# A change to a kernel

A Trainium2 kernel in Tile. Each change is traced through the code before it is run; then its result is given, and at the end why.

## The inputs

From the reference program:

~~~python
D_MODEL = 1024
BATCH = 1
SEQ = 512
DEPTH = 2
GRID_W = 64
CTX_LEN = 256
N_MOD = 9
D_FF = 2816
EPS = 1e-6
S5_WIDTH = D_MODEL // 2
S5_GROUP = 16
S5_GROUPS = S5_WIDTH // S5_GROUP
S5_STATE = 64
POOL_WINDOWS = (2, 4, 8, 16)
POOL_WIDTH = D_MODEL - S5_WIDTH
POOL_GROUP = POOL_WIDTH // len(POOL_WINDOWS)
EVEN_MIX_WIDTH = S5_WIDTH + POOL_WIDTH
GDN_HEADS = 8
GDN_HEAD_DIM = D_MODEL // GDN_HEADS
GDN_WIDTH = GDN_HEADS * GDN_HEAD_DIM
GDN_CONV = 7
GDN_CHUNK = 64
GDN_IN_WIDTH = 4 * GDN_WIDTH + 4 * GDN_HEADS
N_EVEN = (DEPTH + 1) // 2
N_ODD = DEPTH // 2
kernel_name = 'hybrid_s5_pool_gdn_diffusion_block'
~~~

The reference program's inputs, by name, type and shape:

~~~text
x: float32 [1, 512, 1024]
c: float32 [1, 1024]
ctx: float32 [1, 256, 1024]
c_ctx: float32 [1024]
w_mod: float32 [2, 1024, 9216]
b_mod: float32 [2, 9216]
norm_g: float32 [2, 3, 1024]
ffn1_w13: float32 [2, 1024, 5632]
ffn1_w2: float32 [2, 2816, 1024]
ffn2_w13: float32 [2, 1024, 5632]
ffn2_w2: float32 [2, 2816, 1024]
ev_w_in: float32 [1, 1024, 1024]
s5_lambda_re: float32 [1, 2, 32, 64]
s5_lambda_im: float32 [1, 2, 32, 64]
s5_log_step: float32 [1, 2, 32]
s5_b_re: float32 [1, 32, 64, 16]
s5_b_im: float32 [1, 32, 64, 16]
s5_c_re: float32 [1, 32, 16, 64]
s5_c_im: float32 [1, 32, 16, 64]
s5_d: float32 [1, 512]
s5_w_glu: float32 [1, 512, 512]
s5_b_glu: float32 [1, 512]
pool_w: float32 [1, 4, 128, 128]
pool_scale: float32 [1, 512]
ev_w_out: float32 [1, 1024, 1024]
gdn_w_in: float32 [1, 1024, 4128]
gdn_conv_w: float32 [1, 7, 3072]
gdn_a_log: float32 [1, 2, 8]
gdn_dt_bias: float32 [1, 2, 8]
gdn_norm_g: float32 [1, 128]
gdn_w_out: float32 [1, 1024, 1024]
final_norm_g: float32 [1024]
~~~

## The kernel

This version passes the check below. Parts that the changes do not touch are left out, as marked.

~~~python
from contextlib import ExitStack
from types import SimpleNamespace
import numpy as np
import concourse.bass as bass
import concourse.tile as tile
from concourse import mybir
from concourse._compat import with_exitstack
F32 = mybir.dt.float32
F32R = mybir.dt.float32r
BF16 = mybir.dt.bfloat16
I32 = mybir.dt.int32
AF = mybir.ActivationFunctionType
ALU = mybir.AluOpType
PSUM = bass.MemoryType.PSUM
P = 128
D = 1024
KD = 8
NX = 512
NC = 256
NT = NX + NC
DFF = 2816
NF = DFF // P
EPS = 1e-6
XS = slice(0, NX)
CS = slice(NX, NT)
STREAMS = (XS, CS)
THIRDS = (slice(0, 256), slice(256, 512), CS)
HN = 256
ALL = slice(None)
V_BMOD = 0
V_NG = V_BMOD + 144
V_FG = V_NG + 48
V_BGLU = V_FG + 8
V_PSC = V_BGLU + 4
V_S5D = V_PSC + 4
V_EYE = V_S5D + 4
V_GNG = V_EYE + 16
V_CONV = V_GNG + 1
V_END = V_CONV + 168
NB = 96
NBX = 64
ORDER_F = list(range(NBX, NB)) + list(range(NBX))
ORDER_B = list(range(NB - 1, NBX - 1, -1)) + list(range(NBX - 1, -1, -1))
CH = [[0, 1]] + [list(range(f, f + 4)) for f in range(2, NF, 4)]
_PR = {}
NORM_LEAD = -1
RP = 0.0
MW = 3
MP2 = 2500.0
PSL = 1
NORM_LEAD2 = 5
EB = 1
TP = 200.0
GP1 = 6
GP2 = 100
PB = 3
SQP = 1
# ... lines 58 to 63 stand in the diff
SIDES = {3: ("left", "right"), 4: ("left", "right"), 6: ("right", "left")}
_Z = 1.0
_L = 0.0
class Flow:
    SLACK = {"tensor": 100.0, "scalar": 100.0, "vector": 100.0, "gpsimd": 100.0, "sync": 100.0}
    HOP = {"tensor": 197.0, "scalar": 142.0, "vector": 127.0, "gpsimd": 105.0, "dma": 0.0, "bank": 60.0}
    TABLE = {AF.Silu: 1, AF.Exp: 2, AF.Ln: 3, AF.Sigmoid: 4, AF.Gelu_apprx_tanh: 5, AF.Sin: 6}
    def __init__(self):
        self.free = dict.fromkeys(("tensor", "scalar", "vector", "gpsimd", "sync"), 0.0)
        self.dma = self.sent = 0.0
        self.writes = {}
        self.bank_of = {}
        self.bank_used = [0.0] * 8
        self.held = [False] * 8
        self.chunk_banks = []
        self.flags = {}
        self.threads = []
        self.now = self.end = 0.0
        self.table = 0
        self.first = {}
        self.cost = {}
        self.used = self.last = self.uset = None
        self.tabs = {}
    @staticmethod
    def region(v):
        row = max(abs(v.ap[0][0]), 1)
        lo = v.offset % row
        hi = lo
        for s, n in list(v.ap)[1:]:
            if s < 0:
                lo += s * (n - 1)
            else:
                hi += s * (n - 1)
        return v.tensor.name, lo, hi + 1
    def ready(self, v, eng):
        name, lo, hi = self.region(v)
        t = 0.0
        for a, b, end, e in self.writes.get(name, ()):
            if a < hi and lo < b and not (e == eng == "tensor"):
                t = max(t, end + self.HOP[e] + (60.0 if eng == "tensor" else 0.0))
        return t
    def account(self, eng, op, a, k):
        self.used = self.used or eng
        aps = [v for v in (*a, *k.values()) if isinstance(v, bass.AP)]
        outs = [aps[0]] + ([k["accum_out"]] if k.get("accum_out") is not None else [])
        ins = [v for v in aps[1:] if v is not k.get("accum_out")]
        t = max(self.free[eng], *(self.ready(v, eng) for v in aps))
        n = 1
        for s in aps[0].shape[1:]:
            n *= s
        if op == "dma_start":
            b = 4.0
            for s in aps[0].shape:
                b *= s
            if eng == "gpsimd":
                self.free[eng] = t + 1040.0
                t += 1040.0
            else:
                self.free[eng] = t + 60.0
                t += 1100.0
            self.dma = max(self.dma, t) + b / 360.0
            self.sent = self.dma + (900.0 if aps[0].tensor.name[:1] != "E" else 4500.0)
            self.note(aps[0], self.sent, "dma")
            return
        banks = [self.bank_of[v.tensor.name] for v in aps if v.tensor.name in self.bank_of]
# ... lines 129 to 139 left out
            m = 1
            for s in ins[0].shape[1:] if ins else ():
                m *= s
            two = op in ("tensor_tensor", "tensor_add", "tensor_sub", "tensor_mul", "tensor_max")
            c = max(n, m) / 0.96 + (69.0 if two or len(ins) < 2 else 130.0)
            if op == "scalar_tensor_tensor" and not isinstance(a[2] if len(a) > 2 else k.get("scalar"), bass.AP):
                c -= 61.0
            if op in ("tensor_scalar", "tensor_copy") and not banks:
                c -= n / 1.92
        else:
            c = n * 0.83 + 140.0 if op == "affine_select" else n / 1.2 + 60.0 if op == "memset" else n * 2.1 + 300.0
        t += c
        self.free[eng] = t
        for v in outs:
            self.note(v, t, eng)
        for b in banks:
            self.bank_used[b] = max(self.bank_used[b], t)
        if t > self.end:
            self.end, self.last = t, eng
    def note(self, v, end, eng):
        name, lo, hi = self.region(v)
        w = [x for x in self.writes.get(name, ()) if not (lo <= x[0] and x[1] <= hi)]
        self.writes[name] = w[-23:] + [(lo, hi, end, eng)]
    def landed(self, v):
        return max([self.now] + [x[2] for x in self.writes[v.tensor.name]])
    def free_at(self, eng):
        return max(self.now, self.free[eng])
    def engine(self, eng, name):
        flow = self
        class Proxy:
            def __getattr__(self, op):
                f = getattr(eng, op)
                def call(*a, **k):
                    r = f(*a, **k)
                    flow.account(name, op, a, k)
                    return r
                setattr(self, op, call)
                return call
        return Proxy()
    def spawn(self, gen, at=None, name=None, prio=5):
        prio = _PR.get(name, prio)
        self.threads.append(SimpleNamespace(gen=gen, ready=self.now if at is None else at, key=None, name=name,
                                            prio=prio, line=None, eng=None))
    def later(self, fn, at=None):
        def g():
            fn()
            return
            yield
        self.spawn(g(), self.free["tensor"] if at is None else at, prio=0)
    def set(self, *key):
        self.flags[key] = max(self.end, self.now)
    @staticmethod
    def line(gen):
        while getattr(gen, "gi_yieldfrom", None) is not None:
            gen = gen.gi_yieldfrom
        return (gen.gi_code, gen.gi_frame.f_lineno) if getattr(gen, "gi_frame", None) is not None else None
    def run(self, name):
        while True:
            best = None
            for t in self.threads:
                if t.key is not None:
                    if t.key not in self.flags:
                        continue
                    t.ready = max(t.ready, self.flags[t.key])
# ... lines 204 to 209 stand in the diff
                     + (TP if s and s != self.table else 0.0), t.prio, t.ready)
                if best is None or r < rank:
                    best, rank, now = t, r, at
            assert best is not None, [(t.name, t.key) for t in self.threads]
            self.now = self.end = now
            self.used = self.last = best.eng = self.uset = None
            free = dict(self.free)
            v = next(best.gen, "end")
            if best.line is not None and self.used is not None:
                self.first[best.line] = self.used
                self.tabs[best.line] = self.uset
                self.cost[best.line] = self.free[self.used] - max(free[self.used], self.now)
            for b in self.chunk_banks:
                self.held[b] = False
            self.chunk_banks = []
            if v == "end":
                self.threads.remove(best)
                if best.name == name:
                    return
                continue
            best.line = self.line(best.gen)
            if v is None:
                best.ready, best.eng = self.end + self.HOP.get(self.last, 0.0), self.last
            elif v == "PE":
                best.ready = max(self.now, self.free["tensor"] - self.SLACK["tensor"])
            elif isinstance(v, tuple):
                best.key = v
            else:
                best.ready = v
class Kern:
    def __init__(self, ctx, tc, A):
        self.ctx, self.tc, self.A = ctx, tc, A
        self.flow = flow = Flow()
        self.nc = SimpleNamespace(**{e: flow.engine(getattr(tc.nc, e), e)
                                     for e in ("tensor", "scalar", "vector", "gpsimd", "sync")})
        self.const = ctx.enter_context(tc.tile_pool(name="const", bufs=1))
        self.psp = ctx.enter_context(tc.tile_pool(name="psum", bufs=1, space=PSUM))
        self.slabp = ctx.enter_context(tc.tile_pool(name="slab", bufs=2))
        self.nps = self.busy = 0
        self.rings, self.sqlast, self.rms = {}, {}, {}
        self.units = {}
        self.nphase = 0
    def bank(self, hold=False):
        f = self.flow
        i = min((b for b in range(8) if not f.held[b]), key=lambda b: f.bank_used[b])
        self.nps += 1
        t = self.psp.tile([P, 512], F32, name=f"ps{self.nps}", tag=f"b{i}", bufs=1)
        f.bank_of[t.tensor.name] = i
        f.writes[t.tensor.name] = [(0, 512, f.bank_used[i], "bank")]
        f.held[i] = True
        if not hold:
            f.chunk_banks.append(i)
        return t
    def get(self):
        while all(self.flow.held):
            yield self.flow.now + 150.0
        return self.bank(True)
    def rel(self, *tiles):
        for t in tiles:
            self.flow.held[self.flow.bank_of[t.tensor.name]] = False
    def evac(self, fn, *tiles):
        def g():
            fn()
            self.rel(*tiles)
# ... lines 274 to 296 left out
    def slab_prep(self, i):
# ... lines 298 to 300 left out
        if src in UNITS and 2 * CU <= j < 2 * NF:
            if j % 2 == 0:
                self.flow.spawn(self.unit_prep(i), name="slab", prio=3)
# ... lines 304 to 306 left out
        def prep():
            nc = self.nc
            raw, n = self.raw.pop(i)
            yield self.flow.landed(raw)
# ... lines 311 to 320 left out
        def g():
            if ("raw", i) not in self.flow.flags:
                yield ("raw", i)
            yield from prep()
        self.flow.spawn(g(), name="slab", prio=3)
    def unit_prep(self, i):
        nc, flow = self.nc, self.flow
        V = nc.vector
# ... lines 329 to 331 left out
        for k in range(2):
            if ("raw", i + k) not in flow.flags:
                yield ("raw", i + k)
            t.append(self.raw.pop(i + k)[0])
            yield flow.landed(t[k])
# ... lines 337 to 344 left out
        if ("slot", i + 1) not in flow.flags:
# ... lines 346 to 358 left out
        if ("sums", ph) not in flow.flags:
            yield ("sums", ph)
        for k in (1, 0):
            n = 2 * (u - CU) + 1 - k
            if n >= 3 and ("sum", ph, n - 3) not in flow.flags:
# ... lines 364 to 373 left out
    def slab(self, src, j, ahead=0):
        i = self.pos + ahead
        assert self.order[i] == (src, j), (self.order[i], src, j)
        if ("slab", i) not in self.flow.flags or self.flow.flags["slab", i] > self.flow.now:
# ... lines 378 to 389 left out
    def flag(self, *key):
        t = self.flow.flags.get(key)
# ... lines 392 to 412 left out
    def setup(self):
# ... lines 414 to 416 left out
        self.xT = self.xs.enter_context(tc.tile_pool(name="xT", bufs=1, side="right")).tile([P, KD, NT], F32, name="xT")
# ... lines 418 to 423 left out
        self.gate = c.tile([P, 2, 3, 2, KD], F32, name="gate")
        self.s5l8 = c.tile([P, 2, 2, 2, 2, 16], F32, name="s5l8")
        self.dram = self.ctx.enter_context(tc.tile_pool(name="dram", bufs=1, space=bass.MemoryType.DRAM))
        self.sqsum = c.tile([P, 776], F32, name="sqsum")
        self.work = self.ctx.enter_context(tc.tile_pool(name="work", bufs=2))
        self.small = self.ctx.enter_context(tc.tile_pool(name="small", bufs=1))
    def mod_finish(self, layer, k, ds, streams):
        nc = self.nc
        n, r = divmod(k, 3)
        for s in streams:
# ... lines 434 to 440 left out
            elif r == 2:
                nc.vector.tensor_scalar(self.gate[:, layer, n, s, ds], m, 0.5 if n != 1 else 1.0, None, op0=ALU.mult)
    def mods_in_x(self, ph, parts):
        nc, flow = self.nc, self.flow
# ... lines 445 to 447 left out
        for ks, streams, pace in parts:
            yield from self.mods(1, [[(k, d) for d in range(KD)] for k in ks], 3, pace, streams,
                                 at=self.xT.rearrange("p a c -> p (a c)"))
        nc.gpsimd.dma_start(self.xT, xd)
        flow.set("x", ph)
    def mods(self, layer, items, bufs, pace, streams=lambda k: (0, 1), beside=None, at=None):
        nc, A, V = self.nc, self.A, self.nc.vector
        flat = [(gi, k, d) for gi, g in enumerate(items) for k, d in g]
        with ExitStack() as es:
            if at is None:
                mp = es.enter_context(self.tc.tile_pool(name=f"mod{layer}{flat[0][1]}", bufs=1, side="right"))
                cbc = mp.tile([P, 2, D], F32, name="cbc")
            else:
                cbc = at[:, :2 * D].rearrange("p (a c) -> p a c", a=2)
            nc.gpsimd.dma_start(cbc, bass.AP(tensor=A["cc"].tensor, offset=A["cc"].offset, ap=[[0, P], [D, 2], [1, D]]))
            w = {}
            def load(i):
                if i < len(flat):
                    _, k, d = flat[i]
                    if at is None:
                        w[i] = mp.tile([P, D], F32, name=f"wm{layer}_{k}_{d}", tag="wm", bufs=bufs)
                    else:
                        w[i] = at[:, (2 + i % bufs) * D:(3 + i % bufs) * D]
# ... lines 471 to 473 left out
            yield max(self.flow.landed(cbc), self.flow.now)
            if beside:
                if MW:
                    yield ("h", 1, MW - 1, KD - 1)
                self.flow.spawn(beside, name="s5", prio=4)
            nc.scalar.activation(cbc, cbc, AF.Silu)
            yield
            for i, (gi, k, d) in enumerate(flat):
                yield self.flow.landed(w[i]) if at is None else self.flow.ready(w[i], "vector")
# ... lines 483 to 485 left out
                for s in streams(k):
                    scr = mp.tile([P, D], BF16, name="mscr", tag="mscr", bufs=1) if at is None else at[:, 5 * D:]
# ... lines 488 to 499 left out
            if beside:
                yield ("s5",)
    def mods_of(self, layer, ks, streams=lambda k: (0, 1), pace=5000.0, beside=None):
        return self.mods(layer, [[(k, d) for d in range(KD)] for k in ks], 2, pace, streams, beside)
    def ring(self, tag):
        q = self.rings.setdefault(tag, [])
        bufs = {"nt": 3, "sq": 2}[tag]
        while True:
            n = len(q)
            old = [("ring", tag, m) for m in range(max(n - 2 * bufs, 0), n - 2 * bufs + 2 - n % 2)]
            old = [k for k in old if k not in self.flow.flags]
# ... lines 511 to 513 left out
        q.append(q[-1] if n % 2 else self.work.tile([P, 512], F32, name=f"{tag}{n}", tag=f"{tag}0", bufs=bufs))
        return q[-1][:, n % 2 * HN:(n % 2 + 1) * HN], ("ring", tag, n)
    def sq_add(self, d, si, ph):
# ... lines 517 to 531 left out
        self.flow.spawn(g(), self.flow.end, name="square", prio=0)
# ... lines 533 to 558 left out
    def norm(self, si, layer, n, ph):
        nc, flow = self.nc, self.flow
# ... lines 561 to 565 left out
        flow.spawn(self.norm_r(si, ph), name="rms", prio=RP)
# ... lines 567 to 570 left out
        for d in range(KD):
            for k in (3 * n, 3 * n + 1):
                if ("mod", layer, k, d) not in flow.flags:
# ... lines 574 to 646 left out
    def open_h7(self, ph):
# ... lines 648 to 653 left out
        self.flow.spawn(self.combine(ph), name="combine", prio=4)
    def combine(self, ph):
        nc, flow = self.nc, self.flow
        V = nc.vector
        hh, hl = self.h
        r, six = self.hr, []
        for x, cs in ((True, slice(0, HN)),) + (((False, slice(HN, HN + P)),) if ph != 6 else ()):
            for si in (0, 1) if x else (2,):
                for d in range(KD):
                    if ("h", ph, si, d) not in flow.flags:
# ... lines 664 to 690 left out
            for t, c in ((4, 3), (1, 0), (5, 1)):
                if ("ch", ph, t, x) not in flow.flags:
# ... lines 693 to 695 left out
        if ("cls", ph) not in flow.flags:
# ... lines 697 to 703 left out
    def accumulate(self, layer, n, m, s, d, acc):
        self.nc.vector.scalar_tensor_tensor(self.xT[:, d, s], acc, self.gate[:, layer, n, m, d:d + 1],
# ... lines 706 to 815 left out
    def ffn7(self, layer, which, with_ctx, ph, nxt):
        nc, flow, tc = self.nc, self.flow, self.tc
        V = nc.vector
# ... lines 819 to 835 left out
        def eight():
# ... lines 837 to 858 left out
            def half(f, x, bank_b, bank_a):
# ... lines 860 to 868 left out
                if all(("e", ph, f, y) in flow.flags for y in ((True, False) if with_ctx else (True,))):
                    nc.gpsimd.dma_start(gd[f], aa[f])
                    flow.set("g", ph, f)
            def evac(u, x):
                if u % 2:
# ... lines 874 to 877 left out
                    flow.spawn(after(f, half(f, x, *bk)), flow.free["tensor"], prio=0)
            def after(f, gen):
                if f and ("g", ph, f - 1) not in flow.flags:
# ... lines 881 to 905 left out
        def part(u, p, bank, low, first=False):
            ti, half, b = PR[p]
            if ("unit", ph, u, ti) not in flow.flags or flow.flags["unit", ph, u, ti] > flow.now:
# ... lines 909 to 924 left out
        def copy(u, p, bank, name):
            def g():
                if ("combined", ph) not in flow.flags:
# ... lines 928 to 930 left out
            flow.spawn(g(), flow.free["tensor"], prio=0)
        def ends(u, p):
            s = st[u]
            def sum_b(bk, half, name):
                if ("cp", ph, u, name) not in flow.flags:
# ... lines 936 to 939 left out
            def sum_a():
                if ("cp", ph, u, "u3") not in flow.flags:
                    yield ("cp", ph, u, "u3")
                if ("b", ph, u, 1) not in flow.flags:
# ... lines 944 to 950 left out
            def last():
                if ("g2", ph, u) not in flow.flags:
# ... lines 953 to 968 left out
            at = flow.free["tensor"]
            if p == 1:
                copy(u, p, s["x"][:, :hw], "p1")
            elif p == 2:
                flow.spawn(sum_b(s["w"], 0, "p1"), at, prio=0)
# ... lines 974 to 977 left out
            elif p == 7:
                copy(u, p, s["x"][:, :hw], "u3")
                flow.spawn(sum_a(), at, prio=0)
            elif p == 3:
                flow.spawn(sum_b(s["y"], 1, "u2"), at, prio=0)
                flow.set("sum", ph, 2 * (u - CU) + 1)
            else:
                flow.spawn(last(), at, prio=0)
        BANK = {1: "x", 6: "x", 7: "x", 4: "x", 2: "w", 5: "y", 3: "y"}
        BEFORE = {6: "p1", 7: "u2", 4: "u3", 3: "p5"}
        def prod(u, p, lows=(False, True)):
            b = BANK[p]
            if p in BEFORE and ("cp", ph, u, BEFORE[p]) not in flow.flags:
# ... lines 991 to 1017 left out
        def done():
            for k in (("g", ph, NF - 2), ("g", ph, NF - 1), ("used", ph, WCH[0][-1])):
                if k not in flow.flags:
# ... lines 1021 to 1023 left out
        flow.spawn(done(), prio=0)
# ... lines 1025 to 1031 left out
        def load(f):
            pl = pool[f in WCH[3]]
            if f in WCH[2]:
                o = WCH[1][WCH[2].index(f)]
                if ("used", ph, o) not in flow.flags:
# ... lines 1037 to 1040 left out
            yield flow.landed(gr)
# ... lines 1042 to 1048 left out
        def loads():
            for f in sum(WCH[1:], ()):
                flow.spawn(load(f), name="load", prio=2)
                yield flow.now + 500.0
        flow.spawn(loads(), name="load", prio=2)
# ... lines 1054 to 1059 left out
        for c in range(3):
            fs, nf = WCH[c], len(WCH[c])
            for d in range(KD):
# ... lines 1063 to 1078 left out
                if ph != 6 and ("x", ph) not in flow.flags:
# ... lines 1080 to 1109 left out
    def s5_const(self):
        nc, A, tc = self.nc, self.A, self.tc
        dr = self.dram
        self.zout = dr.tile([4, P, 2, 1152], F32, name="zout")
        self.inT = dr.tile([4, P, 2048], F32, name="inT")
        self.kcd = dr.tile([4, P, 240], F32, name="kcd")
        V = nc.vector
        es = ExitStack()
        pp = es.enter_context(tc.tile_pool(name="s5a", bufs=1, side="right"))
        p = pp.tile([P, 3, 32], F32, name="s5p")
        nc.gpsimd.dma_start(p, A["s5p"])
        bc = pp.tile([P, 2, 256], F32, name="s5bc")
        nc.gpsimd.dma_start(bc, A["s5b"])
        f = pp.tile([P, 4, 32], F32, name="s5f")
        pw = [pp.tile([P, 4, 32], F32, name=f"s5pw{i}") for i in range(4)]
        def powers():
            with tc.tile_pool(name="s5t", bufs=1, side="right") as sp:
                yield from self.s5_powers(sp, p, f, pw)
            yield self.flow.landed(bc)
            V.tensor_scalar(bc[:, 1], bc[:, 1], -1.0, None, op0=ALU.mult)
            self.flow.set("powers")
        def tables():
            yield ("powers",)
            def times(E, y, x, c, d, k, kind):
                n = y.shape[3]
                c = [c[:, i:i + 2, 16 * d + 4 * k:16 * d + 4 * k + 4][:, :, :, None].to_broadcast([P, 2, 4, n])
                     for i in (0, 2)]
                u = zp.tile([P, 512], F32, name="s5u", tag="ist")[:, :8 * n].rearrange("p (r q n) -> p r q n", r=2, q=4)
                w = [list(a) for a in x.ap]
                E.tensor_mul(y, x, c[0])
                yield
                E.tensor_mul(u, bass.AP(tensor=x.tensor, offset=x.offset + w[1][0], ap=[w[0], [-w[1][0], 2]] + w[2:]), c[1])
                yield
                (E.tensor_sub if kind else E.tensor_add)(y, y, u)
                yield
            with tc.tile_pool(name="s5z", bufs=1, side="right") as zp:
                for k in range(4):
                    pk = yield from self.get()
                    for d in range(2):
                        fbd = zp.tile([P, 2, 4, 32], F32, name=f"fbd{k}{d}", tag="fbd")
                        V.memset(fbd, 0.0)
                        for kind in range(2):
                            E = (nc.vector, nc.gpsimd)[S5E[2 * kind + d]]
                            ne = 8 + kind
                            z = zp.tile([P, 1152], F32, name=f"z{k}{d}{kind}", tag="s5z")[:, :128 * ne].rearrange(
                                "p (r q s) -> p r q s", r=2, q=4)
                            def run(e, n):
                                s = e if d == 0 else ne - e - n
                                return z[:, :, :, 16 * s:16 * (s + n)]
                            if kind == 0:
                                b = bc[:, :, 64 * k:64 * k + 64].rearrange("p r (q i) -> p r q i", q=4)
                                yield from times(E, run(0, 1), b, f, d, k, 0)
                            else:
                                for ri in range(2):
                                    nc.gpsimd.dma_start(run(0, 1)[:, ri], A["s5c"][:, ri, 64 * k:64 * k + 64].rearrange(
                                        "p (q i) -> p q i", q=4))
                                yield self.flow.landed(z)
                            for i in range(3):
                                yield from times(E, run(1 << i, 1 << i), run(0, 1 << i), pw[i], d, k, kind)
                            if kind == 1:
                                yield from times(E, run(8, 1), run(0, 1), pw[3], d, k, kind)
                                nc.gpsimd.dma_start(self.zout[k][:, d], z.rearrange("p r q s -> p (r q s)"))
                                sent = self.flow.sent
                                for q in range(4):
                                    o = pk[32 * q:32 * q + 32, d * P:(d + 1) * P]
                                    for ri in range(2):
# ... lines 1176 to 1182 stand in the diff
                                V.tensor_copy(fbd[rs, :, :, 16 * h:16 * h + 16],
                                              run(0, 1)[rs])
                            for ri in range(2):
                                pt = yield from self.get()
                                for q in range(4):
                                    nc.tensor.transpose(pt[:, q * P:(q + 1) * P], z[:, ri, q], self.ident)
                                yield
                                ist = zp.tile([P, 512], F32, name=f"ist{k}{d}{ri}", tag="ist")
                                nc.scalar.activation(ist, pt, AF.Copy)
                                self.rel(pt)
                                nc.gpsimd.dma_start(self.inT[k][:, (2 * d + ri) * 512:(2 * d + ri + 1) * 512], ist)
                                yield self.flow.sent
                    kc = zp.tile([P, 512], F32, name=f"kc{k}", tag="ist")[:, :240]
                    nc.scalar.activation(kc[:, :128], pk[:, P:2 * P], AF.Copy)
                    nc.scalar.activation(kc[:, 128:], pk[:, 16:P], AF.Copy)
                    V.tensor_add(kc[:, 112:128], kc[:, 112:128], pk[:, 0:16])
                    V.scalar_tensor_tensor(kc[:, 112:128], self.vecs[:, V_EYE:V_EYE + 16],
                                           self.vecs[:, V_S5D + k:V_S5D + k + 1], kc[:, 112:128],
                                           op0=ALU.mult, op1=ALU.add)
                    self.rel(pk)
                    nc.gpsimd.dma_start(self.kcd[k], kc)
                    yield self.flow.sent
            self.flow.set("s5")
        return powers, tables, es
    def s5_powers(self, sp, p, f, pw):
        nc = self.nc
        V = nc.vector
        yield self.flow.landed(p)
        n = 0
        def t32(dt=F32):
            nonlocal n
            n += 1
            return sp.tile([P, 32], dt, name=f"s5t{n}")
        def exp(z):
            x, k, r, y = t32(), t32(), t32(), t32()
            V.tensor_scalar(x, z, -88.0, 88.0, op0=ALU.max, op1=ALU.min)
            yield
            V.tensor_scalar(k, x, 1.4426950408889634, 12582912.0, op0=ALU.mult, op1=ALU.add)
            yield
            V.tensor_scalar(k, k, 12582912.0, None, op0=ALU.subtract)
            yield
            V.scalar_tensor_tensor(r, k, -0.693359375, x, op0=ALU.mult, op1=ALU.add)
            yield
            V.scalar_tensor_tensor(r, k, 2.12194440e-4, r, op0=ALU.mult, op1=ALU.add)
            yield
            V.tensor_scalar(y, r, 1.9875691500e-4, 1.3981999507e-3, op0=ALU.mult, op1=ALU.add)
            yield
            for c in (8.3334519073e-3, 4.1665795894e-2, 1.6666665459e-1, 5.0000001201e-1):
                V.tensor_mul(y, y, r)
                yield
                V.tensor_scalar(y, y, c, None, op0=ALU.add)
                yield
            V.tensor_mul(y, y, r)
            yield
            V.scalar_tensor_tensor(y, y, 1.0, r, op0=ALU.mult, op1=ALU.mult)
            yield
            V.tensor_add(y, y, r)
            yield
            V.tensor_scalar(y, y, 1.0, None, op0=ALU.add)
            yield
            e = t32(I32)
            V.tensor_scalar(e, k, 127.0, 8388608.0, op0=ALU.add, op1=ALU.mult)
            yield
            V.tensor_mul(y, y, e.bitcast(F32))
            yield
# ... lines 1248 to 1260 left out
        V.tensor_scalar(k, a, 0.15915494309189535, 12582912.0, op0=ALU.mult, op1=ALU.add)
        yield
        V.tensor_scalar(k, k, 12582912.0, None, op0=ALU.subtract)
# ... lines 1264 to 1400 left out
    def mixer0(self, ph, nxt):
        nc, A, tc, flow = self.nc, self.A, self.tc, self.flow
        V = nc.vector
# ... lines 1404 to 1420 left out
        def load_in():
            yield ("h", ph, 2, 0)
            for i in range(16):
# ... lines 1424 to 1428 left out
                flow.flags["it", i] = flow.landed(it[i])
# ... lines 1430 to 1478 left out
        def at(f, b, shift=0, step=16):
# ... lines 1480 to 1482 left out
        def advance(m, d, src, dst):
# ... lines 1484 to 1487 left out
            t = [self.work.tile([P, 512], F32, name=f"ad{i}", tag="nt0", bufs=3)[:, :384].rearrange(
# ... lines 1489 to 1493 left out
        def recurrence():
# ... lines 1495 to 1500 left out
            V.memset(at(ORDER_F[0], ORDER_B[0] + 1), 0.0)
            for n in range(0, NB - 2, 2):
                f, b, f1, b1, f2, b2 = (o[n + i] for i in range(3) for o in (ORDER_F, ORDER_B))
                t = self.work.tile([P, 512], F32, name=f"rt{n}", tag="nt0", bufs=3)[:, :128].rearrange(
                    "p (a d r q) -> p a d r q", a=2, d=2, r=2)
                V.tensor_mul(t[:, 0], at(f, b + 1), l16[:, 0])
                V.tensor_mul(t[:, 1], at(f, b + 1, 16, -16), l16[:, 1])
                V.tensor_add(t[:, 0], t[:, 0], at(f1 + 1, b1))
                V.tensor_add(at(f2, b2 + 1), t[:, 0], t[:, 1])
# ... lines 1510 to 1515 left out
        for m in range(4):
            flow.spawn(turn(m), name="turn", prio=2)
        flow.spawn(load_in(), name="load")
        flow.spawn(s5_in(), name="s5in", prio=2)
        flow.spawn(recurrence(), name="rec", prio=1)
# ... lines 1521 to 1574 left out
        for j in range(4):
            flow.spawn(pool(j), name=f"pool{j}", prio=2)
# ... lines 1577 to 1635 left out
        for m in range(4):
            flow.spawn(s5_out(m), name=f"s5out{m}", prio=2)
# ... lines 1638 to 1644 left out
        for m in range(4):
            flow.spawn(split_g(m), prio=1)
# ... lines 1647 to 1651 left out
        with tc.tile_pool(name="m0a", bufs=1, side="right") as op:
            ya = (op.tile([P, 4, NT], F32R, name="yah"), op.tile([P, 4, NT], F32R, name="yal"))
            sgp = left.enter_context(tc.tile_pool(name="m0s", bufs=1))
            for j in range(2):
                w = yield from self.slab("glu", j)
                for i in range(2):
# ... lines 1658 to 1663 left out
                    def gate(m=m, px=px, pc=pc):
                        sg = sgp.tile([P, NT], F32, name=f"sg{m}", tag="sg", bufs=2)
                        b = self.vecs[:, V_BGLU + m:V_BGLU + m + 1]
                        nc.scalar.activation(sg[:, XS], px, AF.Sigmoid, bias=b)
                        nc.scalar.activation(sg[:, CS], pc[:, :NC], AF.Sigmoid, bias=b)
                        V.tensor_mul(sg, sg, gT[:, m])
                        self.split(ya[0][:, m], ya[1][:, m], sg)
                        flow.set("ya", m)
                    self.evac(gate, px, pc)
# ... lines 1673 to 1678 left out
    def mixer1(self, ph, nxt):
        nc, A, tc, flow = self.nc, self.A, self.tc, self.flow
        V = nc.vector
# ... lines 1682 to 1689 left out
        tri = self.work.tile([P, 512], F32, name="tri", tag="nt0", bufs=3).rearrange("p (k i) -> p k i", k=4)
# ... lines 1691 to 1693 left out
        ogd = self.dram.tile([8, P, NX], F32, name="ogd")
        zd = self.dram.tile([8, P, NX], F32, name="zd")
# ... lines 1696 to 1698 left out
        def gates():
# ... lines 1700 to 1705 left out
            tmp = [self.work.tile([P, 512], F32, name=f"gt{i}", tag="sq0", bufs=2) for i in range(2)]
# ... lines 1707 to 1731 left out
            cen = [self.work.tile([P, 512], F32, name=f"gcen{i}", tag="nt0", bufs=3) for i in range(2)]
# ... lines 1733 to 1776 left out
        def ht(name, shape, bufs=1, dt=F32):
# ... lines 1778 to 1806 left out
        def conv(half):
            for i in range(half, 24, 2):
                hd, (nm, base, n) = i // 3, PROJ[i % 3]
                if ("pad", i) not in flow.flags:
# ... lines 1811 to 1878 left out
        def pre():
# ... lines 1880 to 1891 left out
            def loads():
                yield ("gd",)
                for hd in range(8):
                    yield from load(hd)
            flow.spawn(loads(), name="loadE", prio=1)
            for hd in range(8):
                R = H[hd]
                E = []
                for d in range(2):
                    if ("El", hd, d) not in flow.flags:
                        yield ("El", hd, d)
                    E.append(Es[hd, d])
                    yield flow.landed(E[d])
# ... lines 1905 to 1962 left out
        def subst():
# ... lines 1964 to 1971 left out
            xms = [self.work.tile([P, 512], F32, name="xm", tag="nt0", bufs=3) for _ in range(2)]
# ... lines 1973 to 2103 left out
                                         pt[f:f + 64, :384].rearrange("p (c i) -> p c i", c=6), AF.Copy, scale=-1.0)
                self.rel(pt)
                yield
                flow.set("solve", hd)
        def scan(d, par):
            for hd in range(par, 8, 2):
                R = H[hd]
                yield ("values", hd)
                yield ("solve", hd)
                if hd >= 2:
                    yield ("finish", hd - 2)
                if "O" not in R:
                    R["O"] = ht("O", [P, 4, P], 2)
                    R["seen"] = set()
                O = R["O"]
                kT, qT = R["kT"], R["qT"]
                if not us:
                    extra = self.work.tile([P, 512], F32, name="u4", tag="nt0", bufs=3)
                    us.extend([ht(f"u{i}", [P, P]) for i in range(8)] + [extra[:, i * P:(i + 1) * P] for i in range(4)])
                kt, v, Sn = us[3 * (2 * d + par):][:3]
                S = None
                for n, c in enumerate(SEQ[d]):
                    last = n == 5
                    if not last:
                        nc.scalar.activation(kt, R["kn"][:, c], AF.Copy, scale=sR[:, d, hd, c:c + 1])
                    if n and c < 4:
                        yield from self.flag("aq", hd)
                    pt = yield from self.get()
                    if S is None:
                        r = R["nv"][:, c]
                    else:
                        nc.tensor.matmul(pt[:, :P], kT[:, chunk(c)], S, start=True, stop=True)
                        if c < 4:
                            nc.tensor.matmul(pt[:, P:2 * P], qT[:, c * P:(c + 1) * P], S, start=True, stop=True)
                        yield
                        r = v
                        V.scalar_tensor_tensor(r, pt[:, :P], neG[:, d, hd, c:c + 1], R["nv"][:, c],
                                               op0=ALU.mult, op1=ALU.add)
                        yield
                    nc.tensor.matmul(pt[:, 2 * P:3 * P], R["N"][d][:, c], r, start=True, stop=True)
                    yield
                    nc.scalar.activation(v, pt[:, 2 * P:3 * P], AF.Copy)
                    if c < 4:
                        if c not in R["seen"]:
                            nc.scalar.activation(O[:, c], pt[:, P:2 * P], AF.Copy, scale=R["sG"][:, d, c:c + 1])
                        else:
                            V.scalar_tensor_tensor(O[:, c], pt[:, P:2 * P], R["sG"][:, d, c:c + 1], O[:, c],
                                                   op0=ALU.mult, op1=ALU.add)
                        R["seen"].add(c)
                    yield
                    if not last:
                        nc.tensor.matmul(pt[:, :P], kt, v, start=True, stop=True)
                    if c < 4:
                        nc.tensor.matmul(pt[:, 3 * P:], R["aq"][d][:, c], v, start=True, stop=True)
                    yield
                    if not last:
                        Sold, S = S, Sn
                        if Sold is None:
                            nc.scalar.activation(S, pt[:, :P], AF.Copy)
                        else:
                            V.scalar_tensor_tensor(S, Sold, eT[:, d, hd, c:c + 1], pt[:, :P], op0=ALU.mult, op1=ALU.add)
                    if c < 4:
                        V.scalar_tensor_tensor(O[:, c], pt[:, 3 * P:], R["sg"][:, c:c + 1], O[:, c],
                                               op0=ALU.mult, op1=ALU.add)
                    self.rel(pt)
                    yield
                flow.set("scan", hd, d)
        def finish():
            for hd in range(8):
                for d in range(2):
                    yield ("scan", hd, d)
                O = H[hd]["O"]
                sq = ht("so", [P, 4], 2)
                for c in range(4):
                    nc.scalar.activation(junk, O[:, c], AF.Square, accum_out=sq[:, c:c + 1])
                yield
                V.tensor_scalar(sq, sq, 1.0 / P, EPS, op0=ALU.mult, op1=ALU.add)
                r = yield from self.rsqrt(self.small, sq, [P, 4], "o")
                V.tensor_mul(O, O, r[:, :, None].to_broadcast([P, 4, P]))
                yield
                pt = yield from self.get()
                for c in range(4):
                    nc.tensor.transpose(pt[:, c * P:(c + 1) * P], O[:, c], self.ident)
                yield
# ... lines 2188 to 2194 stand in the diff
            flow.spawn(g, name=n, prio=p)
        for i in range(24):
            if i >= 3:
                yield ("pad", i - 1)
                first = yield from self.project("gin", [tile(i)], ph, lambda j: not 16 <= j < 32)
            elif i == 2:
                yield from self.project_evac("gin", [32], ph, take_ab)
            flow.spawn(take(i)(*first[i if i < 3 else 0]), flow.free["tensor"], name="take", prio=1)
        def z(j):
            def fn(px, pc):
                t = self.work.tile([P, 512], F32, name="z", tag="sq0", bufs=2)
                nc.scalar.activation(t, px, AF.Silu)
                nc.sync.dma_start(zd[j - 24], t)
                flow.set("z", j - 24)
            return fn
        for hd in range(8):
            yield from self.project_evac("gin", [24 + hd], ph, z, lambda j: False)
        yield ("z", 7)
        self.hs.close()
        self.xs = ExitStack()
        self.xT = self.xs.enter_context(tc.tile_pool(name="xT1", bufs=1)).tile([P, KD, NX], F32, name="xT1")
        nc.sync.dma_start(self.xT, self.xspill)
# ... lines 2217 to 2236 stand in the diff
                w = yield from self.slab("gout", (6 * j + k) // 8)
                yield from self.flag("oT", k)
                self.mm3(a, w, (6 * j + k) % 8, oT, (ALL, k, ALL), k == 0, k == 5)
                yield "PE"
                if (6 * j + k) % 8 == 7:
                    self.slab_done()
            self.evac(lambda j=j, a=a: self.accumulate(1, 1, 0, XS, j, a), a)
        yield ("finish", 7)
        hpes.close()
        es.close()
        self.open_h7(nxt)
        w = {}
        for m, si in self.thirds(False, 2, nxt)[0]:
            if si == 0:
                w[m] = yield from self.slab("gout", 6 + m, m)
            for i in range(4):
                a = yield from self.get()
                for k in range(2):
                    yield from self.flag("oT", 6 + k)
                    self.mm3(a[:, :HN], w[m], 2 * i + k, oT, (ALL, 6 + k, THIRDS[si]), k == 0, k == 1)
                yield "PE"
                self.evac(lambda d=4 * m + i, si=si, a=a: self.accumulate_sq(1, 1, si, d, a[:, :HN], nxt), a)
            if si == 1:
                self.slab_done()
        flow.set("m1")
        ops.close()
    def final_norm(self, ph, si):
        nc = self.nc
        s = THIRDS[si]
        yield ("sq", ph, si, KD - 1)
        flow = self.flow
        flow.spawn(self.norm_r(si, ph), name="rms", prio=RP)
        yield ("rms", ph, si)
        rb = self.rms[si]
        for d in range(KD):
            t, done = yield from self.ring("nt")
            nc.vector.scalar_tensor_tensor(t, self.xT[:, d, s], self.vecs[:, V_FG + d:V_FG + d + 1], rb[:, :HN],
                                           op0=ALU.mult, op1=ALU.mult)
            (nc.sync if d % 2 else nc.scalar).dma_start(self.A["out"][d][:, s], t)
            self.flow.set(*done)
            yield self.free_in("vector", 200.0)
        self.rel(rb)
        self.flow.set("out", si)
    def mods_first(self, beside):
        nc, A, flow = self.nc, self.A, self.flow
        with self.tc.tile_pool(name="modf", bufs=1, side="right") as mp:
            cT = mp.tile([P, KD, 2], F32, name="cT")
            nc.gpsimd.dma_start(cT, A["cT"])
            parts = [(c, k) for c in range(4) for k in range(4)]
            w = {}
            def load(i):
                if i < len(parts):
                    c, k = parts[i]
                    w[i] = mp.tile([P, 2, 512], F32, name=f"wf{i}", tag="wf", bufs=4)
                    nc.gpsimd.dma_start(w[i], A["wmodf"][c][:, 2 * k:2 * k + 2])
            for i in range(4):
                load(i)
            flow.spawn(beside, name="s5", prio=4)
            yield flow.landed(cT)
            nc.scalar.activation(cT, cT, AF.Silu)
            yield
            for c in range(4):
                pt = yield from self.get()
                for k in range(4):
                    i = 4 * c + k
                    yield flow.landed(w[i])
# ... lines 2303 to 2324 left out
    def squares(self, si):
        s = STREAMS[si]
        for d in range(KD):
            if d % 2 == 0:
                self.nc.scalar.dma_start(self.xT[:, d:d + 2, s], self.A[("x", "ctx")[si]][:, d:d + 2])
            yield self.flow.ready(self.xT[:, d, s], "scalar")
            for i in ((0, 1), (2,))[si]:
                self.sq_add(d, i, 1)
    def aside(self):
        one = lambda k: (0,)
        powers, tables, es = self.s5_const()
        yield from self.mods_first(powers())
        yield from self.mods_of(0, (2, 4, 3, 5, 7, 6, 8), pace=MP, beside=tables())
# ... lines 2338 to 2343 left out
        yield from self.mods_in_x(4, [((4, 3), both, 0.5 * MPS), ((5, 7, 6, 8), one, 0.3 * MPS)])
    def body(self, until=None):
        flow, nc, A = self.flow, self.nc, self.A
# ... lines 2347 to 2354 left out
        flow.spawn(self.aside(), name="aside", prio=5)
        flow.spawn(self.squares(0), name="sq0")
        flow.spawn(self.squares(1), name="sq1")
# ... lines 2358 to 2361 left out
        for ph, (layer, n) in phases.items():
            for si in range(3 if ph < 6 else 2):
                flow.spawn(self.norm(si, layer, n, ph), name=f"norm{ph}{si}", prio=1 + si)
        for si in range(2):
            flow.spawn(self.final_norm(7, si), name=f"final{si}", prio=1)
# ... lines 2367 to 2394 left out
    def run(self, until=None):
# ... lines 2396 to 2399 left out
        self.flow.spawn(self.body(until), name="main", prio=6)
# ... lines 2401 to 2427 left out
    I = {k: np.asarray(v) for k, v in inputs.items()}
# ... lines 2429 to 2493 left out
    slot, r, m = np.arange(P)[:, None, None], np.arange(32)[None, :, None], np.arange(16)[None, None, :]
# ... lines 2495 to 2513 left out
~~~

## The check

Each version is built for the chip and then run in the instruction-level simulator with its race detector on. The run must end, and the outputs must be finite and agree with the reference within bounds. A version can fail by a data race, a semaphore race, a deadlock, NaN or inf, wrong values, a read of memory that it has not written, or a refusal by the build. The simulator fills memory that was never written with NaN and refuses most reads of bytes that still belong to an earlier tile. Tile gives a tile its slot at its first write; tiles of one tag take their slots in the order in which the code first writes them, while other ready work may be reordered; a deadlock over slots is found when the kernel is built.

## Change 1, to the kernel above

~~~diff
--- before.py
+++ after.py
@@ -58,6 +58,8 @@
 S5E = [0, 0, 1, 1]
 MP = 5000.0
 MPS = 9000.0
+LAG = 1000.0
+LATE = 6
 CU = 2
 UNITS = {"ffn02": 3, "ffn11": 4, "ffn12": 6}
 WCH = ((19, 20), tuple(range(9)), tuple(range(9, 16)), (16, 17, 18, 21))
@@ -204,6 +206,8 @@
                     t.key = None
                 e = self.first.get(t.line)
                 at = max(t.ready - _Z * self.SLACK[e] * (e == t.eng), self.free[e] - self.SLACK[e]) if e else t.ready
+                if e == "tensor" and t.name == "s5":
+                    at = max(at, t.ready + LAG)
                 at = max(at, self.now)
                 s = self.tabs.get(t.line)
                 r = (at + (_L if t.name in ("aside", "s5") and e != "tensor" else 0.0)
@@ -1176,7 +1180,7 @@
                                         nc.tensor.matmul(o, fbd[:, ri, q], z[:, ri, q, 16 * d:16 * d + 128],
                                                          start=ri == 0, stop=ri == 1)
                                 yield
-                                yield sent
+                                yield sent + 4000.0
                                 continue
                             for h in range(2):
                                 rs = slice(64 * h, 64 * h + 64)
@@ -2188,7 +2192,11 @@
                 on = O.rearrange("p c i -> p (c i)")
                 nc.scalar.activation(on, pt, AF.Copy, scale=self.vecs[:, V_GNG:V_GNG + 1])
                 self.rel(pt)
-                nc.sync.dma_start(ogd[hd], on)
+                if hd < LATE:
+                    nc.sync.dma_start(ogd[hd], on)
+                else:
+                    yield ("zg",)
+                    gate(hd, on)
                 flow.set("finish", hd)
         for n, g, p in (("conv", conv(0), 4), ("conv", conv(1), 4), ("norms", norms(), 3), ("pre", pre(), 3), ("values", values(), 2), ("blocks", subst(), 2), ("subst", loop(), 2), ("place", place(), 2), ("levels", levels(), 2), ("scan0", scan(0, 0), 1),
                         ("scan1", scan(1, 0), 1), ("scan2", scan(0, 1), 1), ("scan3", scan(1, 1), 1), ("finish", finish(), 1), ("gates", gates(), 0)):
@@ -2217,20 +2225,26 @@
         ops = ExitStack()
         op = ops.enter_context(tc.tile_pool(name="oT", bufs=1))
         oT = (op.tile([P, 8, NX], F32R, name="oTh"), op.tile([P, 8, NX], F32R, name="oTl"))
-        def gated():
-            for hd in range(8):
-                z, o = (self.work.tile([P, 512], F32, name=f"{n}{hd}", tag="sq0", bufs=2) for n in ("zg", "og"))
-                nc.sync.dma_start(z, zd[hd])
-                if ("finish", hd) not in flow.flags:
-                    yield ("finish", hd)
-                nc.sync.dma_start(o, ogd[hd])
-                yield max(flow.landed(o), flow.landed(z))
-                V.tensor_mul(o, o, z)
-                nc.scalar.activation(oT[0][:, hd], o, AF.Copy)
-                V.tensor_sub(oT[1][:, hd], o, oT[0].bitcast(F32)[:, hd])
-                flow.set("oT", hd)
-                yield
-        flow.spawn(gated(), name="gated", prio=2)
+        of = [t.bitcast(F32) for t in oT]
+        def gate(hd, o):
+            p = self.work.tile([P, 512], F32, name=f"og{hd}", tag="sq0", bufs=2)
+            V.tensor_mul(p, o, of[0][:, hd])
+            nc.scalar.activation(oT[0][:, hd], p, AF.Copy)
+            V.tensor_sub(oT[1][:, hd], p, of[0][:, hd])
+            flow.set("oT", hd)
+        def gated(hd):
+            if ("finish", hd) not in flow.flags:
+                yield ("finish", hd)
+            nc.sync.dma_start(of[1][:, hd], ogd[hd])
+            yield flow.ready(of[1][:, hd], "vector") + 1500.0
+            if ("zg",) not in flow.flags:
+                yield ("zg",)
+            gate(hd, of[1][:, hd])
+        for i in range(2):
+            nc.sync.dma_start(of[0][:, 4 * i:4 * i + 4], zd[4 * i:4 * i + 4].rearrange("h p n -> p h n"))
+        flow.flags["zg",] = flow.ready(of[0], "vector")
+        for hd in range(LATE):
+            flow.spawn(gated(hd), name="gated", prio=2)
         for j in range(8):
             a = (yield from self.get())
             for k in range(6):
~~~

### Trace

**1. The diff, hunk by hunk.**
- Constants: `LAG = 1000.0` and `LATE = 6`.
- `Flow.run`: for threads named `s5` whose next line is a tensor line, the modelled start becomes at least `t.ready + LAG`. It touches no buffer.
- `s5_const.tables`: `yield sent` becomes `yield sent + 4000.0`, after the `fbd` matmuls into `pk`.
- `finish()`: heads 0..5 still DMA `on` to `ogd[hd]`. Heads 6 and 7 wait for `("zg",)` and call `gate(hd, on)`.
- `gated`: the single thread with two `sq0` tiles per head goes. Two DMAs now load all of `zd` into an F32 view of `oT[0]`, six threads load `ogd[hd]` into an F32 view of `oT[1]`, and `gate` uses one `sq0` tile `p`.

**2. Scheduler lag.** `e` can be None, and then `e == "tensor"` is False. `t.ready` is a number for any thread whose key is None or already met. The value `at` only ranks threads and sets `self.now`; `best` is still always found when a thread is eligible. A thread with a fixed `t.ready` is chosen once its rank is lowest, so the lag cannot starve it. The waits between conflicting accesses come from generated semaphores; these times choose the order in which the code is traced.

**3. Tables delay.** The `continue` path is taken for kind 1, so 4 × 2 = 8 times, adding about 32 µs of modelled time plus the lags. Inside the `s5` thread the order of writes to tags `fbd`, `s5z` and `ist` is unchanged. Question: could a reader of `zout`, `inT` or `kcd` now be emitted before its writer? `mods` ends with `if beside: yield ("s5",)`, so the `mod0` pool and the rest of `aside` wait for it. `load_in` waits for `("h", ph, 2, 0)`, and its next lines are left out, as is the body that starts `mixer0`. The printed lines show no such early read, but no printed line excludes it either. It stays as a residual risk.

PSUM: `pk` is held by `get()` until `self.rel(pk)`. A longer hold takes one of 8 banks, and others loop in `get()` with `now + 150.0`.

**4. Names.** `finish` refers to `gate`, which is assigned later in `mixer1`, so it is a closure cell. Heads 6 and 7 reach it only after `yield ("zg",)`, and that flag is set after `def gate`. The key in `flow.flags["zg",]` is the tuple `("zg",)`, the same key as yielded. `gates` is a different name. `gate` itself reads `of` and `oT`, both assigned before it.

**5. zd complete before the two loads?** `zd[4*i:4*i+4]` for i = 0 reads heads 0..3 and for i = 1 heads 4..7. Both are emitted right after `yield ("z", 7)`. Formerly each head was read separately. Is z6 surely emitted before z7? Each evacuation is a fresh thread with `line` None, so `e` is None and `at` is its ready time. Its projection was issued earlier, and tensor free time only rises, so head 6 ranks before head 7. Within `fn`, the DMA to `zd[j - 24]` precedes `flow.set("z", ...)`. So all eight writes come first in the code, and Tile turns the DRAM overlap into waits on DMA completion. The Trainium skill's DMA page says that two DMAs on one queue are not ordered, so that wait is needed; it comes from the tracked tile `zd`.

Shapes: the source rearranged is [128, 4, 512] and the destination `of[0][:, 4i:4i+4]` is [128, 4, 512], F32 on both sides, so no cast is asked of the sync queue. The partition is dim 0 on the SBUF side.

**6. Head 0 by hand.** `gated(0)` waits for `("finish", 0)`, set after `nc.sync.dma_start(ogd[hd], on)`. It loads `of[1][:, 0]`, then `gate(0, of[1][:, 0])`:
- `p` = o × z, reading `of[1][:, 0]` and `of[0][:, 0]`.
- ACT writes `oT[0][:, 0]` from `p`. This overwrites z after the multiply read it, a write-after-read across VectorE and ScalarE on the same tile, which Tile orders.
- `V.tensor_sub(oT[1][:, hd], p, of[0][:, hd])` reads the rounded high part after ACT, and overwrites o, which has been consumed.

The result is high + low of o·z, the same as the removed lines. The sub's output is disjoint from both inputs. Head 3 and head 5 are the same with other columns. The loads for heads 0..3 and 4..7 fill all of `oT[0]`, and no later DMA touches it, so no finished high part is overwritten. The old code already read ACT's write through `bitcast(F32)`, so tracking across the view is in use.

**7. Heads 6 and 7.** `on` is O after the gain activation, [128, 512] F32, and `gate` multiplies it by `of[0][:, 6]`. `oT[1][:, 6]` is written only by the sub and nobody reads it earlier. `pt` is released before the wait, so no bank is held.

O has 2 buffers. `scan` waits for `finish hd - 2`: head 6 waits for 4 and head 7 for 5, neither held back by `zg`. No printed wait needs 6 or 7 except main's `yield ("finish", 7)`, which comes after `zg` is set and after the six-head accumulation. That accumulation needs only `oT` 0..5. Main's route to `zg` passes `("pad", ...)`, the z projections and `("z", 7)`, none of them behind finish 6. There is no cycle.

`hpes.close()` follows `("finish", 7)`, so the reads of `on` are emitted before O's pool closes.

**8. Slots of `sq0`.** `p` is allocated, written and last read inside one call with no yield, so threads cannot interleave two half-used tiles. With 2 slots, head n needs only an earlier `p` (or a z tile) to be released, and their readers come earlier in the code. The `sq` ring shares the tag, but `accumulate_sq` is reached only after oT 6 and 7 are flagged, so its half-used tiles cannot stand between. That closes the slot question.

**9. oT's bytes.** Both pools open where they did; no size changes. First writes are now DMAs instead of ACT/DVE writes, after `self.hs.close()`; Tile makes them wait for accessors of any earlier occupant.

**10. Operand rules.** All gate operands are in SBUF, full partitions, starting in quadrant 0. Could the build object to F32 DMA bytes in a tile that F32R matmuls read? Every head's columns are rewritten by an ACT or DVE write with F32R output before `mm3`, and `self.flag("oT", k)` puts that write first. The Trainium skill does not say that a builder check looks at overwritten writers. This is residual too.

**11. Forecast.** No printed line gives a race, stale read, cycle or wrong value. The riskiest new access is ACT overwriting z in `oT[0][:, hd]`, closed by `V.tensor_mul(p, o, of[0][:, hd])` coming first on a tracked tile. The remaining doubts are the F32 writes into F32R tiles and the later `s5` tables. The version is expected to pass.

Verdict before the run: it passes the check (chance of passing: 70 in 100).

### Result

The version passed the check. It also gave the right result on a Trainium2 chip.

## Why change 1 passed

A near version deadlocked:

~~~text
DeadlockException: Deadlock detected!
Tile og3_23146 (needed by I-23147, InstDMACopy from kernel.py::175) is waiting for a slot of tag 'nt0' of pool 'work' (bufs=3); all of that tag's slots are held by og2_23144, u4_19778, xm_18993.
If the tiles on a line above must be live at the same time, raise bufs= for their tag or give some of them another tag.
  line 2531, in kernel: with tile.TileContext(nc) as tc:
~~~

From that version to this one (the hunks that bear on the fault; 2 others are left out):

~~~diff
--- before.py
+++ after.py
@@ -2227,31 +2226,24 @@
         op = ops.enter_context(tc.tile_pool(name="oT", bufs=1))
         oT = (op.tile([P, 8, NX], F32R, name="oTh"), op.tile([P, 8, NX], F32R, name="oTl"))
-        def gate(hd, o, z):
-            V.tensor_mul(o, o, z)
-            nc.scalar.activation(oT[0][:, hd], o, AF.Copy)
-            V.tensor_sub(oT[1][:, hd], o, oT[0].bitcast(F32)[:, hd])
+        of = [t.bitcast(F32) for t in oT]
+        def gate(hd, o):
+            p = self.work.tile([P, 512], F32, name=f"og{hd}", tag="sq0", bufs=2)
+            V.tensor_mul(p, o, of[0][:, hd])
+            nc.scalar.activation(oT[0][:, hd], p, AF.Copy)
+            V.tensor_sub(oT[1][:, hd], p, of[0][:, hd])
             flow.set("oT", hd)
-        def loads():
-            for hd in range(8):
-                if hd >= 2:
-                    yield ("oT", hd - 2)
-                z = zs[hd] = self.work.tile([P, 512], F32, name=f"zg{hd}", tag="sq0", bufs=2)
-                nc.sync.dma_start(z, zd[hd])
-                flow.flags["zg", hd] = flow.landed(z)
-        def gated():
-            for hd in range(LATE):
-                if ("finish", hd) not in flow.flags:
-                    yield ("finish", hd)
-                o = self.work.tile([P, 512], F32, name=f"og{hd}", tag="nt0", bufs=3)
-                nc.sync.dma_start(o, ogd[hd])
-                flow.set("og", hd)
-                flow.spawn(one(hd, o), name="gated", prio=2)
-        def one(hd, o):
-            yield flow.landed(o)
-            if ("zg", hd) not in flow.flags:
-                yield ("zg", hd)
-            gate(hd, o, zs[hd])
-        flow.spawn(loads(), name="loadz", prio=2)
-        flow.spawn(gated(), name="gated", prio=2)
+        def gated(hd):
+            if ("finish", hd) not in flow.flags:
+                yield ("finish", hd)
+            nc.sync.dma_start(of[1][:, hd], ogd[hd])
+            yield flow.ready(of[1][:, hd], "vector") + 1500.0
+            if ("zg",) not in flow.flags:
+                yield ("zg",)
+            gate(hd, of[1][:, hd])
+        for i in range(2):
+            nc.sync.dma_start(of[0][:, 4 * i:4 * i + 4], zd[4 * i:4 * i + 4].rearrange("h p n -> p h n"))
+        flow.flags["zg",] = flow.ready(of[0], "vector")
+        for hd in range(LATE):
+            flow.spawn(gated(hd), name="gated", prio=2)
         for j in range(8):
             a = (yield from self.get())
~~~

The easiest place to break was slot pressure. In the near version `gated` took each `og{hd}` from `tag="nt0", bufs=3`. The message names the three holders when `og3` asks: `og2`, `u4` and `xm`. `u4` is long-lived: it supplies `us[8]` to `us[11]`, used by both scans with `d` = 1 up to heads 6 and 7. With `xm` holding another slot, one was left for the `og` tiles; `og2` had it, so `og3` had to wait for a release.

`og2` is freed only after `gate(2, ...)`, which needs `zg2`, loaded on the same sync queue as `og3`. Likely the blocked `og3` load stood before a DMA that this release needed; the message does not name that edge.

Here `nc.sync.dma_start(of[1][:, hd], ogd[hd])` lands o in `oT[1]`, and z lands in `of[0]`, so no load on this path asks for an `nt0` slot. The one ring tile, `p` in `sq0`, is allocated, written and last read inside `gate` with no yield. The in-place reuse is sound because `V.tensor_mul(p, o, of[0][:, hd])` is traced before the overwrites and Tile orders tracked tiles. The deciding rule, that tiles of one tag share `bufs` slots, comes from the Tile description and the message.

The trace in hindsight. Step 8 decided it, with step 6 closing the in-place reuse. Step 2 is false in "only ranks threads and sets `self.now`": the code has `self.now = self.end = now`. Step 7 is false in "No printed wait needs 6 or 7 except main's": `yield from self.flag("oT", 6 + k)` also waits on heads 6 and 7, after `("finish", 7)`. Step 8 is incomplete in "only an earlier `p` (or a z tile)": the `gt0` and `gt1` tiles of `gates` also take `sq0`. Step 5's order of z6 before z7 rested on left-out lines of `evac`; step 3's readers, step 7's slab route and step 9's earlier occupants rested on other left-out lines. The pass settles the F32 writes into F32R tiles and the later `s5` tables for this build; the chip run gave the right result. The trace never weighed `nt0`, whose long holders sank the near version.

To carry over. When loads are staged through a shared ring tag, list the long-lived tiles already holding its slots and check what the remaining slot's release needs on the same DMA queue; here, landing the loads in the destination tile avoided that ring.
